# Transformer block: sliding-window attention with sinks, then gated convolutional feed-forward network

A Trainium2 kernel in Tile, and a series of changes to it. Each change is traced through the code, then its result is given.

The kernel scales the transposed input by the norm gain, splits activations and weights into high and low F32R parts, and forms each projection from three matmuls per tile pair that accumulate in one of eight named PSUM banks. Query projections run as a generator, and, after the first two, each step of it and of the first output products draws on a table of planned events that issues the scores, softmax, transposes and value products of 32 attention units. The output projection, two norms and the residual follow, then 44 feed-forward column blocks taken in 11 chunks of four, whose down products accumulate in `y` before the last norm and store. Weights arrive by DMA in the two `raw` slots and are split into eight `wh` and eight `wl` slots by the scalar and vector engines. Tracked reads and writes give the semaphores between engines, and `keep_in_program_order` fixes the order of matmuls and transposes.

## The inputs

The reference program's inputs, by name, type and shape:

~~~text
x: float32 [1, 512, 2048]
rel_bias_table: float32 [32, 32]
hgrn_lb_logits: float32 [1, 2048]
norm_g: float32 [1, 4, 2048]
ffn_w_up: float32 [1, 2048, 11264]
ffn_conv: float32 [1, 3, 11264]
ffn_w_down: float32 [1, 5632, 2048]
swa_w_in: float32 [1, 2048, 3072]
swa_w_out: float32 [1, 2048, 2048]
swa_sinks: float32 [1, 32]
diff_w_in: float32 [0, 2048, 6144]
diff_w_out: float32 [0, 2048, 2048]
diff_lambda: float32 [0, 4, 64]
diff_subln_g: float32 [0, 128]
hgrn_w_in: float32 [0, 2048, 8192]
hgrn_w_out: float32 [0, 2048, 2048]
hgrn_norm_g: float32 [0, 128]
dsa_w_in: float32 [0, 2048, 4176]
dsa_w_out: float32 [0, 2048, 2048]
~~~

## The kernel

This version passes the check below.

~~~python
import math
from contextlib import ExitStack
import numpy as np
import concourse.bass as bass
import concourse.tile as tile
from concourse import mybir
from concourse._compat import with_exitstack
from concourse.masks import make_identity
F32 = mybir.dt.float32
F32R = mybir.dt.float32r
AF = mybir.ActivationFunctionType
ALU = mybir.AluOpType
PSUM = bass.MemoryType.PSUM
DRAM = bass.MemoryType.DRAM
P = 128
D = 2048
S = 512
NT = S // P
KT = D // P
DFF = 5632
NF = DFF // P
HD = 64
NH = 32
NKV = 8
WIN = 128
NBUCK = 32
EPS = 1e-6
MASKED = -1.0e30
QH = P // 2
WK = P + QH
BLEN = 2 * P
FC = 4
ND = D // 512
@with_exitstack
def trunk(ctx, tc, xT, x, gcol, grow, table, onehot, masked, sinks, conv,
          wkv, wq, wo, wup, wdn, out):
    nc = tc.nc
    pool = lambda name, bufs, **kw: tc.tile_pool(name=name, bufs=bufs, **kw)
    const = ctx.enter_context(pool("const", 1))
    wraw = ctx.enter_context(pool("wraw", 2))
    wsp = ctx.enter_context(pool("wsp", 8))
    ps = ctx.enter_context(pool("ps", 1, space=PSUM))
    dr = ctx.enter_context(pool("dr", 1, space=DRAM))
    acts = ctx.enter_context(ExitStack())
    act = acts.enter_context(pool("act", 1))
    def bank(i):
        return ps.tile([P, 512], F32, name=f"b{i}", bufs=1)
    ah = act.tile([P, NT, KT, P], F32R, name="ah")
    al = act.tile([P, NT, KT, P], F32R, name="al")
    def split(hi, lo, src):
        nc.scalar.activation(hi, src, AF.Copy)
        nc.vector.tensor_tensor(lo, src, hi.bitcast(F32), ALU.subtract)
    def weights(dram, u):
        raw = wraw.tile([P, 1024], F32, name="raw")
        nc.sync.dma_start(raw, dram[u])
        hi = wsp.tile([P, 1024], F32R, name="wh")
        lo = wsp.tile([P, 1024], F32R, name="wl")
        split(hi, lo, raw)
        return hi, lo
    def mm(o, l, r, start, stop):
        tc.keep_in_program_order(nc.tensor.matmul(o, l, r, start=start, stop=stop))
    def flip(o, src):
        tc.keep_in_program_order(nc.tensor.transpose(o, src, ident))
    def prod(o, lhs, rhs, start, stop):
        (lh, ll), (rh, rl) = lhs, rhs
        mm(o, lh, rh, start, False)
        mm(o, lh, rl, False, False)
        mm(o, ll, rh, False, stop)
    def cols(w, k):
        return tuple(t[:, k * P:(k + 1) * P] for t in w)
    def wide(w, k):
        return tuple(t[:, k * 512:(k + 1) * 512] for t in w)
    def moving(kt, t0=0, t1=NT):
        return ah[:, t0:t1, kt, :], al[:, t0:t1, kt, :]
    def station(b, kt):
        return ah[:, b, kt, :], al[:, b, kt, :]
    def project(o, dram, u0):
        o3 = o.rearrange("p (a b) -> p a b", a=NT)
        for u in range(2):
            w = weights(dram, u0 + u)
            for k in range(8):
                kt = u * 8 + k
                prod(o3, cols(w, k), moving(kt), kt == 0, kt == KT - 1)
                yield
    def rstd(r, ss, n, work):
        v = work.tile([P, 4], F32, name="rs")
        nc.vector.tensor_scalar(v[:, 0:1], ss, 1.0 / n, EPS, ALU.mult, ALU.add)
        nc.scalar.activation(v[:, 1:2], v[:, 0:1], AF.Sqrt)
        nc.vector.reciprocal(v[:, 2:3], v[:, 1:2])
        nc.vector.scalar_tensor_tensor(v[:, 3:4], v[:, 2:3], v[:, 0:1], v[:, 2:3], ALU.mult, ALU.mult)
        nc.vector.tensor_scalar(v[:, 3:4], v[:, 3:4], -0.5, 1.5, ALU.mult, ALU.add)
        nc.vector.tensor_tensor(r, v[:, 2:3], v[:, 3:4], ALU.mult)
    warm = const.tile([P, P], F32, name="warm")
    nc.vector.memset(warm, 0.0)
    for _ in range(6):
        mm(bank(7)[:, :P], warm, warm, True, True)
    ident = const.tile([P, P], F32, name="ident")
    make_identity(nc, ident)
    gc = const.tile([P, KT], F32, name="gc")
    nc.vector.memset(gc[:, 0:1], 0.0)
    nc.scalar.activation(gc[:, 0:1], gc[:, 0:1], AF.Copy)
    sink = const.tile([P, NKV, 2], F32, name="sink")
    cw = const.tile([P, 2 * NF, 3], F32, name="cw")
    od = dr.tile([3, 2, P, NT, 512], F32, name="od")
    ed = dr.tile([NH, BLEN], F32, name="ed")
    rd = dr.tile([NT, P], F32, name="rd")
    with ExitStack() as att:
        one = att.enter_context(pool("one", 1))
        rc = one.tile([P, NT], F32, name="rc")
        rb = one.tile([P, S], F32, name="rb")
        vs = one.tile([P, NT, NKV, P], F32R, name="vs")
        kn = one.tile([P, 4, S], F32, name="kn")
        hot = one.tile([P, 2 * BLEN + NH], F32, name="hot")
        oh, mk, tb = hot[:NBUCK, :BLEN], hot[:NH, BLEN:2 * BLEN], hot[:NBUCK, 2 * BLEN:]
        pts = [one.tile([P, 2, 2, 2 * P], F32, name=f"pt{i}") for i in range(2)]
        with ExitStack() as ph:
            pa = ph.enter_context(pool("pa", 3))
            def token_half(b, h, ss):
                r = pa.tile([P, 1024], F32, name="xr")
                nc.sync.dma_start(r, x[b * P:(b + 1) * P, h * 1024:(h + 1) * 1024])
                nc.scalar.activation(r, r, AF.Square, accum_out=ss[:, h:h + 1])
                if h == 1:
                    nc.vector.tensor_tensor(ss[:, 0:1], ss[:, 0:1], ss[:, 1:2], ALU.add)
                    rstd(rc[:, b:b + 1], ss[:, 0:1], D, pa)
            def x_slice(kt, src):
                src = src.rearrange("p (a b) -> p a b", a=NT)
                nc.scalar.activation(ah[:, :, kt, :], src, AF.Copy, scale=gc[:, kt:kt + 1])
                nc.vector.scalar_tensor_tensor(al[:, :, kt, :], src, gc[:, kt:kt + 1],
                                               ah[:, :, kt, :].bitcast(F32), ALU.mult, ALU.subtract)
            pkv = [bank(i) for i in range(8)]
            ss = None
            for kt in range(KT):
                if kt == 0:
                    for h in range(2):
                        r = pa.tile([P, 512], F32, name="xs")
                        nc.sync.dma_start(r, xT[:, h * 512:(h + 1) * 512])
                        if h == 0:
                            nc.scalar.dma_start(gc, gcol)
                            w = [wsp.tile([P, 1024], F32R, name=n) for n in ("wh", "wl")]
                            raw = wraw.tile([P, 1024], F32, name="raw")
                            for c in (slice(0, 512), slice(512, 1024)):
                                nc.sync.dma_start(raw[:, c], wkv[0, :, c])
                                split(w[0][:, c], w[1][:, c], raw[:, c])
                        x_slice(h, r)
                elif kt % 2 == 0:
                    r = pa.tile([P, 1024], F32, name="xr")
                    nc.sync.dma_start(r, xT[:, kt * 512:(kt + 2) * 512])
                    for h in range(2):
                        x_slice(kt + h, r[:, h * 512:(h + 1) * 512])
                if kt:
                    w = weights(wkv, kt)
                if kt == 3:
                    for t, src in ((tb, table), (oh, onehot), (mk, masked)):
                        nc.scalar.dma_start(t, src)
                    for e in range(2):
                        nc.scalar.dma_start(sink[e * HD:(e + 1) * HD],
                                            sinks[e:e + 1].to_broadcast([HD, 2 * NKV]).rearrange("p (j g) -> p j g", g=2))
                    nc.scalar.dma_start(cw, conv)
                if 4 <= kt < 12:
                    if kt % 2 == 0:
                        ss = pa.tile([P, 2], F32, name="ss")
                    token_half((kt - 4) // 2, kt % 2, ss)
                if kt == 12:
                    nc.scalar.dma_start(rd.rearrange("b p -> p b"), rc)
                    nc.scalar.dma_start(rb, rd.rearrange("b p -> (b p)")[None, :].to_broadcast([P, S]))
                for i in range(4):
                    o3 = pkv[i].rearrange("p (a b) -> p a b", a=NT)
                    prod(o3, cols(w, i), moving(kt), kt == 0, kt == KT - 1)
                for b in range(NT):
                    prod(pkv[4 + b], station(b, kt), wide(w, 1), kt == 0, kt == KT - 1)
            for i in range(4):
                nc.vector.tensor_tensor(kn[:, i, :], pkv[i], rb, ALU.mult)
        kvp = att.enter_context(pool("kvp", 2))
        sp = att.enter_context(pool("sp", 3))
        two = att.enter_context(pool("two", 2))
        small = att.enter_context(pool("small", 4))
        nc.gpsimd.memset(pts[0], 0.0)
        nc.gpsimd.memset(pts[1], 0.0)
        for b in range(NT):
            vn = two.tile([P, 512], F32, name="qn")
            nc.vector.tensor_scalar_mul(vn, pkv[4 + b], rc[:, b:b + 1])
            v4 = vn.rearrange("p (j e d) -> p j e d", e=2, d=HD)
            t4 = vs[:, b].rearrange("p (j e) (s d) -> p j e s d", e=2, s=2)
            for e in range(2):
                nc.scalar.activation(t4[:, :, e, e, :], v4[:, :, e, :], AF.Copy)
                nc.vector.tensor_tensor(t4[:, :, e, 1 - e, :], v4[:, :, e, :],
                                        t4[:, :, e, e, :].bitcast(F32), ALU.subtract)
        xk = {}
        bias = {}
        def keys(j):
            i, e = divmod(j, 2)
            a, b = slice(e * HD, (e + 1) * HD), slice((1 - e) * HD, (2 - e) * HD)
            t = kvp.tile([P, 2, S], F32R, name="xk")
            src = kn[a, i, :]
            nc.scalar.activation(t[a, e, :], src, AF.Copy)
            nc.scalar.activation(t[b, 1 - e, :], src, AF.Copy)
            hi = t[a, e, :].bitcast(F32)
            nc.vector.tensor_tensor(t[b, e, :], src, hi, ALU.subtract)
            nc.scalar.activation(t[a, 1 - e, :], t[b, e, :].bitcast(F32), AF.Copy)
            xk[j] = t
            bias[j] = two.tile([P, 2, WK], F32, name="bias")
            for e in range(2):
                nc.scalar.dma_start(bias[j][e * HD:(e + 1) * HD],
                                    bass.AP(tensor=ed.tensor, offset=ed.offset + (4 * j + e) * BLEN,
                                            ap=[[1, HD], [2 * BLEN, 2], [1, WK]]))
        sq = {}
        def proj_q(t):
            pq = bank(t % 2)
            yield from project(pq, wq, 2 * t)
            qn = two.tile([P, S], F32, name="qn")
            nc.vector.scalar_tensor_tensor(qn, pq, HD ** -0.5, rb, ALU.mult, ALU.mult)
            s2 = sp.tile([P, 2 * NT, 2, QH], F32R, name="sq")
            for e in range(2):
                a, b = slice(e * HD, (e + 1) * HD), slice((1 - e) * HD, (2 - e) * HD)
                src = qn[a].rearrange("p (b q) -> p b q", q=QH)
                nc.scalar.activation(s2[a, :, e, :], src, AF.Copy)
                nc.vector.tensor_tensor(s2[b, :, e, :], src, s2[a, :, e, :].bitcast(F32), ALU.subtract)
            sq[t] = s2
        o32 = {}
        class Unit:
            def __init__(self, u):
                self.u = u
                self.j, self.n = divmod(u, NT)
                self.pt = pts[u % 2]
                self.th = {}
            def span(self, s):
                if self.n:
                    return QH * s, WK
                return P, QH * (s + 1)
            def scores(self, s):
                j, n = self.j, self.n
                if s == 0:
                    self.st = small.tile([P, 4, 4], F32, name="st")
                st, pt = self.st, self.pt
                k0, nk = self.span(s)
                pc = bank(2 if self.u == 31 else 2 + (2 * self.u + s + 1) % 3).rearrange("p (g k) -> p g k", g=2)
                for g in range(2):
                    q = sq[2 * j + g][:, 2 * n + s].rearrange("p e q -> p (e q)")
                    for v in range(2):
                        key = xk[j][:, v, (n - 1) * P + k0:(n - 1) * P + k0 + nk]
                        mm(pc[:, g, :nk], q, key, v == 0, v == 1)
                for g in range(2):
                    m = 2 * s + g
                    nc.vector.tensor_tensor_reduce(pt[:, s, g, k0:k0 + nk], pc[:, g, :nk],
                                                   bias[j][:, g, :nk][:, ::-1], 1.0,
                                                   sink[:, j, g:g + 1], ALU.add, ALU.max, st[:, 0, m:m + 1])
                if s == 0:
                    return
                nc.vector.tensor_scalar_mul(st[:, 1, :], st[:, 0, :], -1.0)
                for m in range(4):
                    k0, nk = self.span(m // 2)
                    p = pt[:, m // 2, m % 2, k0:k0 + nk]
                    nc.scalar.activation(p, p, AF.Exp, bias=st[:, 1, m:m + 1], accum_out=st[:, 2, m:m + 1])
                d3 = st[:, 3, :].rearrange("p (s g) -> p s g", s=2)
                nc.vector.tensor_tensor(d3, sink[:, j, None, :].to_broadcast([P, 2, 2]),
                                        st[:, 0, :].rearrange("p (s g) -> p s g", s=2), ALU.subtract)
                nc.scalar.activation(st[:, 3, :], st[:, 3, :], AF.Exp)
                nc.vector.tensor_tensor(st[:, 2, :], st[:, 2, :], st[:, 3, :], ALU.add)
                nc.vector.reciprocal(st[:, 2, :], st[:, 2, :])
                for m in range(4):
                    k0, nk = self.span(m // 2)
                    p = pt[:, m // 2, m % 2, k0:k0 + nk]
                    if m:
                        nc.vector.tensor_scalar_mul(p, p, st[:, 2, m:m + 1])
                    else:
                        nc.scalar.activation(p, p, AF.Copy, scale=st[:, 2, m:m + 1])
            def turn(self, c):
                if c == 0 and self.n == 0:
                    return
                pp = bank(5 + c)
                for m in range(4):
                    flip(pp[:, m * P:(m + 1) * P], self.pt[:, m // 2, m % 2, c * P:(c + 1) * P])
                th = two.tile([P, 512], F32R, name="th")
                tl = two.tile([P, 512], F32R, name="tl")
                split(th, tl, pp)
                self.th[c] = th, tl
            def values(self, c):
                j, n = self.j, self.n
                if c == 0 and n == 0:
                    return
                if c == 0 or n == 0:
                    self.po = bank(7)
                v = vs[:, n - 1 + c, j, :]
                for k in range(2):
                    mm(self.po, v, self.th[c][k], k == 0 and (c == 0 or n == 0), c == 1 and k == 1)
                if c == 0:
                    return
                i, e = divmod(j, 2)
                if e == 0:
                    o32[n] = two.tile([P, 512], F32, name="o32", bufs=4)
                o, po = o32[n], self.po
                a, b = slice(e * HD, (e + 1) * HD), slice((1 - e) * HD, (2 - e) * HD)
                nc.scalar.activation(o[a], po[b], AF.Copy)
                nc.vector.tensor_tensor(o[a], po[a], o[a], ALU.add)
                if e == 0:
                    return
                if i == 3:
                    hi, lo = ah[:, n, 12:16, :], al[:, n, 12:16, :]
                else:
                    hi = two.tile([P, 4, P], F32R, name="oh", bufs=1)
                    lo = two.tile([P, 4, P], F32R, name="ol", bufs=1)
                src = o.rearrange("p (s g q) -> p s g q", s=2, q=QH)
                split(hi.rearrange("p g (s q) -> p s g q", s=2), lo.rearrange("p g (s q) -> p s g q", s=2), src)
                if i < 3:
                    for v, t in enumerate((hi, lo)):
                        nc.sync.dma_start(od[i, v, :, n, :], t.bitcast(F32).rearrange("p g q -> p (g q)"))
        def reload(i):
            for v, t in enumerate((ah, al)):
                nc.sync.dma_start(t[:, :, 4 * i:4 * i + 4, :].bitcast(F32),
                                  od[i, v].rearrange("p n (g q) -> p n g q", g=4))
        d0 = {}
        uo = {}
        def first_out():
            for i in range(3):
                reload(i)
            for toks, bs in (((0, 1), (0, 1)), ((2, 3), (3, 4))):
                for b, k in zip(toks, bs):
                    d0[b] = bank(k)
                for u in range(6):
                    if u not in uo:
                        uo[u] = weights(wo, u)
                    for b in toks:
                        for k in range(2):
                            prod(d0[b], station(b, 2 * u + k), wide(uo[u], k), u + k == 0, False)
                            yield
        def fillers():
            for t in range(2, 16):
                yield from proj_q(t)
            yield from first_out()
        events = {}
        def plan(at, f, *a):
            events.setdefault(at, []).append((f, a))
        for u in range(NKV * NT):
            t = Unit(u)
            at = 32 * t.j + 6 + (8 if t.j < NKV - 1 else 6) * t.n
            if t.n == 0 and u:
                plan(at - 10, keys, t.j)
            plan(at, t.scores, 0)
            plan(at + (3 if u == 31 else 1), t.scores, 1)
            for c in range(2):
                plan(at + 11 + c, t.turn, c)
                plan(at + 18 + c, t.values, c)
        for t in range(2):
            for _ in proj_q(t):
                pass
            if t == 0:
                pe = bank(7)
                mm(pe[:NH, :BLEN], tb, oh, True, True)
                nc.vector.tensor_tensor(mk, pe[:NH, :BLEN], mk, ALU.add)
                nc.scalar.dma_start(ed, mk)
                keys(0)
        at = 0
        for _ in fillers():
            for f, a in events.pop(at, ()):
                f(*a)
            at += 1
        for k in sorted(events):
            for f, a in events[k]:
                f(*a)
    x2d = dr.tile([NT, P, D], F32, name="x2d")
    acc = ctx.enter_context(pool("acc", 1, side="right"))
    y = acc.tile([P, NT, D], F32, name="y")
    with ExitStack() as op:
        gp = op.enter_context(pool("gp", 1))
        xs = op.enter_context(pool("xs", 2))
        small = op.enter_context(pool("small2", 4))
        g1 = gp.tile([P, D], F32, name="g1")
        g2 = gp.tile([P, D], F32, name="g2")
        nc.scalar.dma_start(g1, grow[0:1, :].to_broadcast([P, D]))
        nc.scalar.dma_start(g2, grow[1:2, :].to_broadcast([P, D]))
        ss = gp.tile([P, NT, 4], F32, name="ssm")
        def evac_m(b, d, o):
            c = slice(d * 512, (d + 1) * 512)
            junk = xs.tile([P, 512], F32, name="junk")
            nc.scalar.activation(junk, o, AF.Square, accum_out=ss[:, b, d:d + 1])
            nc.vector.tensor_tensor(y[:, b, c], o, g1[:, c], ALU.mult)
        def finish_tok(b):
            s1 = small.tile([P, 4], F32, name="s1")
            nc.vector.tensor_reduce(s1[:, 0:1], ss[:, b, :], mybir.AxisListType.X, ALU.add)
            rstd(s1[:, 1:2], s1[:, 0:1], D, small)
            xt = xs.tile([P, D], F32, name="xt")
            nc.sync.dma_start(xt, x[b * P:(b + 1) * P, :])
            s2 = small.tile([P, 4], F32, name="s2")
            for h in range(2):
                c = slice(h * 1024, (h + 1) * 1024)
                nc.vector.scalar_tensor_tensor(y[:, b, c], y[:, b, c], s1[:, 1:2], xt[:, c], ALU.mult, ALU.add)
                nc.scalar.activation(xt[:, c], y[:, b, c], AF.Square, accum_out=s2[:, h:h + 1])
            nc.scalar.dma_start(x2d[b], y[:, b, :])
            nc.vector.tensor_tensor(s2[:, 2:3], s2[:, 0:1], s2[:, 1:2], ALU.add)
            rstd(s2[:, 3:4], s2[:, 2:3], D, small)
            for h in range(4):
                c = slice(h * 512, (h + 1) * 512)
                nc.vector.scalar_tensor_tensor(xt[:, c], y[:, b, c], s2[:, 3:4], g2[:, c], ALU.mult, ALU.mult)
            return xt
        xn = {}
        def turn_tok(b, kt, bks):
            if kt % 4 != 2:
                return
            h = kt // 4
            pp = bank(bks[h])
            for k in range(4):
                flip(pp[:, k * P:(k + 1) * P], xn[b][:, (4 * h + k) * P:(4 * h + k + 1) * P])
            d = (slice(None), b, slice(4 * h, 4 * h + 4))
            split(ah[d].rearrange("p a b -> p (a b)"), al[d].rearrange("p a b -> p (a b)"), pp)
        def oproj(d, o):
            for u in range(8):
                w = weights(wo, 8 * d + u)
                for b in range(NT):
                    for k in range(2):
                        kt = 2 * u + k
                        prod(o[b], station(b, kt), wide(w, k), kt == 0, kt == KT - 1)
            for b in range(NT):
                evac_m(b, d, o[b])
        w = [weights(wo, u) for u in (6, 7)]
        for b in range(NT):
            for k in range(4):
                prod(d0[b], station(b, 12 + k), wide(w[k // 2], k % 2), False, k == 3)
            evac_m(b, 0, d0[b])
        oproj(1, [bank(k) for k in (2, 5, 6, 7)])
        oproj(2, [bank(k) for k in (0, 1, 3, 4)])
        ws = [weights(wo, 24 + u) for u in range(8)]
        for b, bk in enumerate((2, 5, 6, 7)):
            o = bank(bk)
            for kt in range(KT):
                prod(o, station(b, kt), wide(ws[kt // 2], kt % 2), kt == 0, kt == KT - 1)
                if b > 1:
                    turn_tok(b - 2, kt, (0, 1, 3, 4))
            evac_m(b, 3, o)
            xn[b] = finish_tok(b)
        wu = {(h, u): weights(wup, 2 * h + u) for h in range(4) for u in range(2)}
        o = [bank(k) for k in (0, 1, 2, 5)]
        def up_part(t0, turns=()):
            for h in range(4):
                o3 = o[h].rearrange("p (a b) -> p a b", a=NT)[:, t0:t0 + 2, :]
                for kt in range(KT):
                    prod(o3, cols(wu[h, kt // 8], kt % 8), moving(kt, t0, t0 + 2), kt == 0, kt == KT - 1)
                    if h in turns:
                        turn_tok(turns[h], kt, (3, 4, 6, 7))
        up_part(0, {2: 2, 3: 3})
        up_part(2)
    ffs = ctx.enter_context(ExitStack())
    hp = ffs.enter_context(pool("hp", 6, side="right"))
    cp = ffs.enter_context(pool("cp", 2, side="right"))
    hs = {}
    def conv_half(o, f, half):
        c = cp.tile([P, S], F32, name=f"c{half}")
        w = cw[:, half * NF + f, :]
        nc.scalar.activation(c, o, AF.Copy, scale=w[:, 2:3])
        nc.vector.scalar_tensor_tensor(c[:, 1:], o[:, :S - 1], w[:, 1:2], c[:, 1:], ALU.mult, ALU.add)
        nc.vector.scalar_tensor_tensor(c[:, 2:], o[:, :S - 2], w[:, 0:1], c[:, 2:], ALU.mult, ALU.add)
        return c
    def gate(f, o):
        cg = conv_half(o[0], f, 0)
        nc.scalar.activation(cg, cg, AF.Silu)
        cv = conv_half(o[1], f, 1)
        nc.vector.tensor_tensor(cv, cg, cv, ALU.mult)
        h = hp.tile([P, 2, S], F32R, name="h")
        split(h[:, 0, :], h[:, 1, :], cv)
        hs[f] = h
    def up(f):
        o = [bank(k) for k in ((0, 1), (2, 5))[f % 2]]
        for half in range(2):
            for _ in project(o[half], wup, 4 * f + 2 * half):
                pass
        gate(f, o)
    cnt = [0]
    def dbank():
        cnt[0] += 1
        return bank((3, 4, 6, 7)[cnt[0] % 4])
    def down_mm(o, c, b, ws, ks, c0=0, n=512):
        for k in ks:
            h = hs[FC * c + k]
            lhs = tuple(h[:, v, b * P:(b + 1) * P] for v in range(2))
            rhs = tuple(t[:, c0:c0 + n] for t in wide(ws[k // 2], k % 2))
            prod(o[:, :n], lhs, rhs, k == 0, k == FC - 1)
    def down_group(c, b, d, ws, o=None, c0=0, n=512):
        if o is None:
            o = dbank()
            down_mm(o, c, b, ws, range(FC), c0, n)
        else:
            down_mm(o, c, b, ws, (FC - 1,))
        cs = slice(d * 512 + c0, d * 512 + c0 + n)
        if c == 0:
            nc.scalar.activation(y[:, b, cs], o, AF.Copy)
        else:
            nc.vector.tensor_tensor(y[:, b, cs], o[:, :n], y[:, b, cs], ALU.add)
    def wd(c, d):
        return [weights(wdn, (c * ND + d) * 2 + u) for u in range(2)]
    def down(c):
        for d in range(ND):
            ws = wd(c, d)
            for b in range(NT):
                down_group(c, b, d, ws)
    NC = NF // FC
    gate(0, o[0:2])
    gate(1, o[2:4])
    up(2)
    up(3)
    for c in range(1, NC):
        up(FC * c)
        down(c - 1)
        for k in range(1, FC):
            up(FC * c + k)
    acts.close()
    fin = ctx.enter_context(pool("fin", 1))
    small = ctx.enter_context(pool("small3", 4))
    g3 = fin.tile([P, D], F32, name="g3")
    nc.scalar.dma_start(g3, grow[2:3, :].to_broadcast([P, D]))
    x2 = [fin.tile([P, D], F32, name=f"x2_{b}") for b in range(NT)]
    for b in range(NT):
        nc.sync.dma_start(x2[b], x2d[b])
    ws = [wd(NC - 1, d) for d in range(ND)]
    for b in range(NT):
        s1 = small.tile([P, 8], F32, name="s1")
        yg = fin.tile([P, D], F32, name="yg", bufs=2)
        o = [None] * ND
        if b == 0:
            o = [dbank() for _ in range(ND)]
            for d in range(ND):
                down_mm(o[d], NC - 1, b, ws[d], range(FC - 1))
        parts = [(d, 512 * d, 512 * d + 512) for d in range(ND)]
        if b == NT - 1:
            parts[3:] = [(3, 1536, 1792), (3, 1792, 2048)]
        for n, (d, c0, c1) in enumerate(parts):
            down_group(NC - 1, b, d, ws[d], o[d], c0 % 512, c1 - c0)
            junk = fin.tile([P, 512], F32, name="junk", bufs=2)
            nc.scalar.activation(junk[:, :c1 - c0], y[:, b, c0:c1], AF.Square, accum_out=s1[:, n:n + 1])
            nc.vector.tensor_tensor(yg[:, c0:c1], y[:, b, c0:c1], g3[:, c0:c1], ALU.mult)
            if n == len(parts) - 2:
                nc.vector.tensor_reduce(s1[:, 5:6], s1[:, 0:n + 1], mybir.AxisListType.X, ALU.add)
        nc.vector.tensor_tensor(s1[:, 6:7], s1[:, 5:6], s1[:, n:n + 1], ALU.add)
        rstd(s1[:, 7:8], s1[:, 6:7], D, small)
        cuts = (0, 1024, 2048) if b < NT - 1 else (0, 768, 1280, 1664, 2048)
        for c0, c1 in zip(cuts, cuts[1:]):
            nc.vector.scalar_tensor_tensor(x2[b][:, c0:c1], yg[:, c0:c1], s1[:, 7:8], x2[b][:, c0:c1],
                                           ALU.mult, ALU.add)
            nc.sync.dma_start(out[b * P:(b + 1) * P, c0:c1], x2[b][:, c0:c1])
def _bucket_constants():
    m = np.arange(BLEN)
    dist = m - (QH - 1)
    n = np.maximum(dist, 0)
    exact = NBUCK // 2
    ratio = np.log(np.maximum(n, 1).astype(np.float32) / exact) / math.log(128 / exact)
    large = np.minimum(exact + (ratio * (NBUCK - exact)).astype(np.int32), NBUCK - 1)
    bucket = np.where(n < exact, n, large)
    live = (dist >= 0) & (dist < WIN)
    onehot = ((bucket[None, :] == np.arange(NBUCK)[:, None]) & live[None, :]).astype(np.float32)
    masked = np.broadcast_to(np.where(live, 0.0, MASKED).astype(np.float32), (NH, BLEN))
    return onehot, np.ascontiguousarray(masked)
def _stationary(w):
    k, n = w.shape
    return np.ascontiguousarray(w.reshape(2, 8, P, n // P, P).transpose(3, 0, 2, 1, 4)).reshape(n // P * 2, P, 1024)
def _moving(w, group):
    k, n = w.shape
    t = w.reshape(k // (group * P), group // 2, 2, P, n // 512, 512).transpose(0, 4, 1, 3, 2, 5)
    return np.ascontiguousarray(t).reshape(-1, P, 1024)
def _layout(x, rel_bias_table, norm_g, ffn_w_up, ffn_conv, ffn_w_down, swa_w_in, swa_w_out, swa_sinks):
    x = x[0]
    win = swa_w_in[0]
    up = ffn_w_up[0].reshape(D, 2, NF, P).transpose(0, 2, 1, 3).reshape(D, 2 * DFF)
    wo = swa_w_out[0].reshape(4, 2, 4, HD, D).transpose(0, 2, 1, 3, 4).reshape(D, D)
    onehot, masked = _bucket_constants()
    return {
        "xT": np.ascontiguousarray(x.T.reshape(KT, P, S).transpose(1, 0, 2)).reshape(P, KT * S),
        "x": np.ascontiguousarray(x),
        "gcol": np.ascontiguousarray(norm_g[0, 0].reshape(KT, P).T),
        "grow": np.ascontiguousarray(norm_g[0, 1:4]),
        "table": np.ascontiguousarray(rel_bias_table),
        "onehot": onehot,
        "masked": masked,
        "sinks": np.ascontiguousarray(swa_sinks[0].reshape(NH // 2, 2).T),
        "conv": np.ascontiguousarray(ffn_conv[0].reshape(3, 2 * NF, P).transpose(2, 1, 0)),
        "wkv": np.ascontiguousarray(win[:, D:].reshape(KT, P, 1024)),
        "wq": _stationary(win[:, :D]),
        "wo": _moving(wo, KT),
        "wup": _stationary(up),
        "wdn": _moving(ffn_w_down[0], FC),
    }
def kernel(x, rel_bias_table, hgrn_lb_logits, norm_g, ffn_w_up, ffn_conv, ffn_w_down,
           swa_w_in, swa_w_out, swa_sinks, diff_w_in, diff_w_out, diff_lambda, diff_subln_g,
           hgrn_w_in, hgrn_w_out, hgrn_norm_g, dsa_w_in, dsa_w_out):
    import concourse.bacc as bacc
    from concourse.bass_utils import run_bass_kernel_spmd
    arrays = _layout(*(np.asarray(a) for a in (x, rel_bias_table, norm_g, ffn_w_up, ffn_conv, ffn_w_down,
                                                swa_w_in, swa_w_out, swa_sinks)))
    nc = bacc.Bacc("TRN2", target_bir_lowering=False, num_devices=1, dynamic_dma_scratch_size=1024)
    args = [nc.dram_tensor(f"in_{n}", a.shape, mybir.dt.from_np(a.dtype), kind="ExternalInput").ap()
            for n, a in arrays.items()]
    args.append(nc.dram_tensor("out_0", (S, D), F32, kind="ExternalOutput").ap())
    with tile.TileContext(nc, schedule_with_timeline_sim=True) as tc:
        trunk(tc, *args)
    r = run_bass_kernel_spmd(nc, [{f"in_{n}": a for n, a in arrays.items()}], core_ids=[0])
    return r.results[0]["out_0"].reshape(1, S, D)
~~~

## The check

Each version is built for the chip and then run in the instruction-level simulator with its race detector on. The run must end, and the outputs must be finite and agree with the reference within bounds. A version can fail by a data race (a PSUM bank conflict among them), a semaphore race, a deadlock, NaN or inf, wrong values, a read of memory that it has not written, or a refusal by the build. The simulator fills memory that was never written with NaN and refuses most reads of bytes that still belong to an earlier tile. Tile gives a tile its slot at its first write; tiles of one tag take their slots in the order in which the code first writes them, while other ready work may be reordered; a deadlock over slots is found when the kernel is built.

## Change 1, to the kernel above

~~~diff
--- before.py
+++ after.py
@@ -512,29 +512,18 @@
     ws = [wd(NC - 1, d) for d in range(ND)]
     for b in range(NT):
         s1 = small.tile([P, 8], F32, name="s1")
-        yg = fin.tile([P, D], F32, name="yg", bufs=2)
-        o = [None] * ND
-        if b == 0:
-            o = [dbank() for _ in range(ND)]
-            for d in range(ND):
-                down_mm(o[d], NC - 1, b, ws[d], range(FC - 1))
-        parts = [(d, 512 * d, 512 * d + 512) for d in range(ND)]
-        if b == NT - 1:
-            parts[3:] = [(3, 1536, 1792), (3, 1792, 2048)]
-        for n, (d, c0, c1) in enumerate(parts):
-            down_group(NC - 1, b, d, ws[d], o[d], c0 % 512, c1 - c0)
+        for d in range(ND):
+            cs = slice(d * 512, (d + 1) * 512)
+            down_group(NC - 1, b, d, ws[d])
             junk = fin.tile([P, 512], F32, name="junk", bufs=2)
-            nc.scalar.activation(junk[:, :c1 - c0], y[:, b, c0:c1], AF.Square, accum_out=s1[:, n:n + 1])
-            nc.vector.tensor_tensor(yg[:, c0:c1], y[:, b, c0:c1], g3[:, c0:c1], ALU.mult)
-            if n == len(parts) - 2:
-                nc.vector.tensor_reduce(s1[:, 5:6], s1[:, 0:n + 1], mybir.AxisListType.X, ALU.add)
-        nc.vector.tensor_tensor(s1[:, 6:7], s1[:, 5:6], s1[:, n:n + 1], ALU.add)
-        rstd(s1[:, 7:8], s1[:, 6:7], D, small)
-        cuts = (0, 1024, 2048) if b < NT - 1 else (0, 768, 1280, 1664, 2048)
-        for c0, c1 in zip(cuts, cuts[1:]):
-            nc.vector.scalar_tensor_tensor(x2[b][:, c0:c1], yg[:, c0:c1], s1[:, 7:8], x2[b][:, c0:c1],
-                                           ALU.mult, ALU.add)
-            nc.sync.dma_start(out[b * P:(b + 1) * P, c0:c1], x2[b][:, c0:c1])
+            nc.scalar.activation(junk, y[:, b, cs], AF.Square, accum_out=s1[:, d:d + 1])
+            nc.vector.tensor_tensor(y[:, b, cs], y[:, b, cs], g3[:, cs], ALU.mult)
+        nc.vector.tensor_reduce(s1[:, 4:5], s1[:, 0:4], mybir.AxisListType.X, ALU.add)
+        rstd(s1[:, 5:6], s1[:, 4:5], D, small)
+        for h in range(2):
+            c = slice(h * 1024, (h + 1) * 1024)
+            nc.vector.scalar_tensor_tensor(x2[b][:, c], y[:, b, c], s1[:, 5:6], x2[b][:, c], ALU.mult, ALU.add)
+            nc.sync.dma_start(out[b * P:(b + 1) * P, c], x2[b][:, c])
 def _bucket_constants():
     m = np.arange(BLEN)
     dist = m - (QH - 1)
@@ -587,7 +576,7 @@
     args = [nc.dram_tensor(f"in_{n}", a.shape, mybir.dt.from_np(a.dtype), kind="ExternalInput").ap()
             for n, a in arrays.items()]
     args.append(nc.dram_tensor("out_0", (S, D), F32, kind="ExternalOutput").ap())
-    with tile.TileContext(nc, schedule_with_timeline_sim=True) as tc:
+    with tile.TileContext(nc) as tc:
         trunk(tc, *args)
     r = run_bass_kernel_spmd(nc, [{f"in_{n}": a for n, a in arrays.items()}], core_ids=[0])
     return r.results[0]["out_0"].reshape(1, S, D)
~~~

The change rewrites the last down-projection loop to take whole 512-column groups, scale `y` in place instead of into `yg`, store in two halves, and build without `schedule_with_timeline_sim`. Two things are to be checked: whether each `AF.Square` read of `y[:, b, cs]` precedes the in-place multiply by `g3`, and whether the slots of `wsp` and the `dbank()` banks can be granted without deadlock under default scheduling.

Inside the rewritten loop `down_group` issues the vector add that writes `y[:, b, cs]`, the scalar engine's `AF.Square` reads that slice, and `nc.vector.tensor_tensor(y[:, b, cs], y[:, b, cs], g3[:, cs], ALU.mult)` overwrites it. The tracked history on these bytes is write, read, write, so the scalar read waits for the add and the multiply waits for the read. The squares are of unscaled `y`. They fill columns 0 to 3 of `s1`, exactly what `tensor_reduce` reads, and only the `x2[b]` update takes the scaled values.

`ws` makes 4 × 2 = 8 `weights` calls, one for each of the eight `wsp` slots of `wh` and `wl`. The eight tiles before them in each tag belong to `up(42)` and `up(43)`, four calls each. Their matmuls stand earlier in the kept program order and wait on none of the new eight.

The 16 groups rotate through banks 3, 4, 6 and 7. Group m + 4 waits for group m's add, which needs only group m's matmuls and an earlier `y`. Every wait points backward in the code, so no circle closes.

Verdict: it passes the check.

Result: the version passed the check.

## Change 2, on top of change 1

~~~diff
--- before.py
+++ after.py
@@ -92,7 +92,8 @@
         nc.vector.tensor_tensor(r, v[:, 2:3], v[:, 3:4], ALU.mult)
     warm = const.tile([P, P], F32, name="warm")
     nc.vector.memset(warm, 0.0)
-    for _ in range(6):
+    nc.scalar.activation(warm[:, 0:1], warm[:, 0:1], AF.Copy)
+    for _ in range(12):
         mm(bank(7)[:, :P], warm, warm, True, True)
     ident = const.tile([P, P], F32, name="ident")
     make_identity(nc, ident)
@@ -392,16 +393,13 @@
                 c = slice(h * 512, (h + 1) * 512)
                 nc.vector.scalar_tensor_tensor(xt[:, c], y[:, b, c], s2[:, 3:4], g2[:, c], ALU.mult, ALU.mult)
             return xt
-        xn = {}
-        def turn_tok(b, kt, bks):
-            if kt % 4 != 2:
-                return
-            h = kt // 4
-            pp = bank(bks[h])
-            for k in range(4):
-                flip(pp[:, k * P:(k + 1) * P], xn[b][:, (4 * h + k) * P:(4 * h + k + 1) * P])
-            d = (slice(None), b, slice(4 * h, 4 * h + 4))
-            split(ah[d].rearrange("p a b -> p (a b)"), al[d].rearrange("p a b -> p (a b)"), pp)
+        def turn_tok(b, xt):
+            for h in range(4):
+                pp = bank(3 + h % 2)
+                for k in range(4):
+                    flip(pp[:, k * P:(k + 1) * P], xt[:, (4 * h + k) * P:(4 * h + k + 1) * P])
+                d = (slice(None), b, slice(4 * h, 4 * h + 4))
+                split(ah[d].rearrange("p a b -> p (a b)"), al[d].rearrange("p a b -> p (a b)"), pp)
         def oproj(d, o):
             for u in range(8):
                 w = weights(wo, 8 * d + u)
@@ -419,25 +417,27 @@
         oproj(1, [bank(k) for k in (2, 5, 6, 7)])
         oproj(2, [bank(k) for k in (0, 1, 3, 4)])
         ws = [weights(wo, 24 + u) for u in range(8)]
+        xn = {}
         for b, bk in enumerate((2, 5, 6, 7)):
             o = bank(bk)
             for kt in range(KT):
                 prod(o, station(b, kt), wide(ws[kt // 2], kt % 2), kt == 0, kt == KT - 1)
-                if b > 1:
-                    turn_tok(b - 2, kt, (0, 1, 3, 4))
+                if kt == 12 and b > 1:
+                    turn_tok(b - 2, xn[b - 2])
             evac_m(b, 3, o)
             xn[b] = finish_tok(b)
         wu = {(h, u): weights(wup, 2 * h + u) for h in range(4) for u in range(2)}
         o = [bank(k) for k in (0, 1, 2, 5)]
-        def up_part(t0, turns=()):
-            for h in range(4):
+        def up_part(t0, hs):
+            for h in hs:
                 o3 = o[h].rearrange("p (a b) -> p a b", a=NT)[:, t0:t0 + 2, :]
                 for kt in range(KT):
                     prod(o3, cols(wu[h, kt // 8], kt % 8), moving(kt, t0, t0 + 2), kt == 0, kt == KT - 1)
-                    if h in turns:
-                        turn_tok(turns[h], kt, (3, 4, 6, 7))
-        up_part(0, {2: 2, 3: 3})
-        up_part(2)
+        up_part(0, (0, 1, 2))
+        turn_tok(2, xn[2])
+        up_part(0, (3,))
+        turn_tok(3, xn[3])
+        up_part(2, range(4))
     ffs = ctx.enter_context(ExitStack())
     hp = ffs.enter_context(pool("hp", 6, side="right"))
     cp = ffs.enter_context(pool("cp", 2, side="right"))
@@ -467,23 +467,22 @@
     def dbank():
         cnt[0] += 1
         return bank((3, 4, 6, 7)[cnt[0] % 4])
-    def down_mm(o, c, b, ws, ks, c0=0, n=512):
+    def down_mm(o, c, b, ws, ks):
         for k in ks:
             h = hs[FC * c + k]
             lhs = tuple(h[:, v, b * P:(b + 1) * P] for v in range(2))
-            rhs = tuple(t[:, c0:c0 + n] for t in wide(ws[k // 2], k % 2))
-            prod(o[:, :n], lhs, rhs, k == 0, k == FC - 1)
-    def down_group(c, b, d, ws, o=None, c0=0, n=512):
+            prod(o, lhs, wide(ws[k // 2], k % 2), k == 0, k == FC - 1)
+    def down_group(c, b, d, ws, o=None):
         if o is None:
             o = dbank()
-            down_mm(o, c, b, ws, range(FC), c0, n)
+            down_mm(o, c, b, ws, range(FC))
         else:
             down_mm(o, c, b, ws, (FC - 1,))
-        cs = slice(d * 512 + c0, d * 512 + c0 + n)
+        cs = slice(d * 512, (d + 1) * 512)
         if c == 0:
             nc.scalar.activation(y[:, b, cs], o, AF.Copy)
         else:
-            nc.vector.tensor_tensor(y[:, b, cs], o[:, :n], y[:, b, cs], ALU.add)
+            nc.vector.tensor_tensor(y[:, b, cs], o, y[:, b, cs], ALU.add)
     def wd(c, d):
         return [weights(wdn, (c * ND + d) * 2 + u) for u in range(2)]
     def down(c):
@@ -512,9 +511,14 @@
     ws = [wd(NC - 1, d) for d in range(ND)]
     for b in range(NT):
         s1 = small.tile([P, 8], F32, name="s1")
+        o = [None] * ND
+        if b == 0:
+            o = [dbank() for _ in range(ND)]
+            for d in range(ND):
+                down_mm(o[d], NC - 1, b, ws[d], range(FC - 1))
         for d in range(ND):
             cs = slice(d * 512, (d + 1) * 512)
-            down_group(NC - 1, b, d, ws[d])
+            down_group(NC - 1, b, d, ws[d], o[d])
             junk = fin.tile([P, 512], F32, name="junk", bufs=2)
             nc.scalar.activation(junk, y[:, b, cs], AF.Square, accum_out=s1[:, d:d + 1])
             nc.vector.tensor_tensor(y[:, b, cs], y[:, b, cs], g3[:, cs], ALU.mult)
~~~

The change lengthens the warm-up, transposes each token block in one `turn_tok` call through banks 3 and 4, and starts the first four final down groups early, one in each of four banks. Two things are to be checked: whether `turn_tok` rewrites a token's `ah` and `al` only between their old and new readers, and whether each `dbank()` partial sum survives until `down_group` adds its last `k`.

Token `b - 2` is last read as `station(b - 2, kt)` in iteration `b - 2`, and `turn_tok(b - 2, xn[b - 2])` is called at `kt == 12` of iteration `b`. Its splits into `ah[d]` and `al[d]` are tracked as writes after those reads. Tokens 0 and 1 are therefore turned in iterations 2 and 3, ahead of `up_part(0, (0, 1, 2))`, whose `moving(kt, 0, 2)` reads only them. Tokens 2 and 3 are turned before `up_part(2, range(4))` reads them. Banks 3 and 4 stay clear of the open groups, which use 2, 5, 6, 7 and later 0, 1, 2, 5.

For `b == 0`, four consecutive `dbank()` calls return four different banks among 3, 4, 6 and 7. Each receives `k` = 0 to 2, nine matmuls of which only the first has `start`. `down_group` then adds `k` = 3 without `start`. The Trainium skill's page "PSUM — Partial Sum Buffer" states that a starting matmul clears the written bits only of its own 2 KiB bank, so each partial sum stays. The fifth `dbank()` call names the bank of `o[0]`, and its first write waits for the add that reads `o[0]`.

Verdict: it passes the check.

Result: the version passed the check.

## Change 3, on top of change 2

~~~diff
--- before.py
+++ after.py
@@ -92,8 +92,7 @@
         nc.vector.tensor_tensor(r, v[:, 2:3], v[:, 3:4], ALU.mult)
     warm = const.tile([P, P], F32, name="warm")
     nc.vector.memset(warm, 0.0)
-    nc.scalar.activation(warm[:, 0:1], warm[:, 0:1], AF.Copy)
-    for _ in range(12):
+    for _ in range(6):
         mm(bank(7)[:, :P], warm, warm, True, True)
     ident = const.tile([P, P], F32, name="ident")
     make_identity(nc, ident)
@@ -128,6 +127,15 @@
                 nc.scalar.activation(ah[:, :, kt, :], src, AF.Copy, scale=gc[:, kt:kt + 1])
                 nc.vector.scalar_tensor_tensor(al[:, :, kt, :], src, gc[:, kt:kt + 1],
                                                ah[:, :, kt, :].bitcast(F32), ALU.mult, ALU.subtract)
+            r = pa.tile([P, 1024], F32, name="xr")
+            oh, mk, tb = r[:NBUCK, :BLEN], r[:NH, BLEN:2 * BLEN], r[:NBUCK, 2 * BLEN:2 * BLEN + NH]
+            nc.scalar.dma_start(tb, table)
+            nc.scalar.dma_start(oh, onehot)
+            nc.scalar.dma_start(mk, masked)
+            pe = bank(7)
+            mm(pe[:NH, :BLEN], tb, oh, True, True)
+            nc.vector.tensor_tensor(mk, pe[:NH, :BLEN], mk, ALU.add)
+            nc.scalar.dma_start(ed, mk)
             pkv = [bank(i) for i in range(8)]
             ss = None
             for kt in range(KT):
@@ -136,12 +144,7 @@
                         r = pa.tile([P, 512], F32, name="xs")
                         nc.sync.dma_start(r, xT[:, h * 512:(h + 1) * 512])
                         if h == 0:
-                            nc.scalar.dma_start(gc, gcol)
-                            w = [wsp.tile([P, 1024], F32R, name=n) for n in ("wh", "wl")]
-                            raw = wraw.tile([P, 1024], F32, name="raw")
-                            for c in (slice(0, 512), slice(512, 1024)):
-                                nc.sync.dma_start(raw[:, c], wkv[0, :, c])
-                                split(w[0][:, c], w[1][:, c], raw[:, c])
+                            w = weights(wkv, 0)
                         x_slice(h, r)
                 elif kt % 2 == 0:
                     r = pa.tile([P, 1024], F32, name="xr")
@@ -150,9 +153,7 @@
                         x_slice(kt + h, r[:, h * 512:(h + 1) * 512])
                 if kt:
                     w = weights(wkv, kt)
-                if kt == 3:
-                    for t, src in ((tb, table), (oh, onehot), (mk, masked)):
-                        nc.scalar.dma_start(t, src)
+                if kt == 1:
                     for e in range(2):
                         nc.scalar.dma_start(sink[e * HD:(e + 1) * HD],
                                             sinks[e:e + 1].to_broadcast([HD, 2 * NKV]).rearrange("p (j g) -> p j g", g=2))
@@ -197,7 +198,7 @@
             nc.scalar.activation(t[b, 1 - e, :], src, AF.Copy)
             hi = t[a, e, :].bitcast(F32)
             nc.vector.tensor_tensor(t[b, e, :], src, hi, ALU.subtract)
-            nc.scalar.activation(t[a, 1 - e, :], t[b, e, :].bitcast(F32), AF.Copy)
+            nc.vector.tensor_tensor(t[a, 1 - e, :], src, hi, ALU.subtract)
             xk[j] = t
             bias[j] = two.tile([P, 2, WK], F32, name="bias")
             for e in range(2):
@@ -261,10 +262,7 @@
                 for m in range(4):
                     k0, nk = self.span(m // 2)
                     p = pt[:, m // 2, m % 2, k0:k0 + nk]
-                    if m:
-                        nc.vector.tensor_scalar_mul(p, p, st[:, 2, m:m + 1])
-                    else:
-                        nc.scalar.activation(p, p, AF.Copy, scale=st[:, 2, m:m + 1])
+                    nc.vector.tensor_scalar_mul(p, p, st[:, 2, m:m + 1])
             def turn(self, c):
                 if c == 0 and self.n == 0:
                     return
@@ -340,16 +338,11 @@
             plan(at + (3 if u == 31 else 1), t.scores, 1)
             for c in range(2):
                 plan(at + 11 + c, t.turn, c)
-                plan(at + 18 + c, t.values, c)
+                plan(at + 17 + c, t.values, c)
+        keys(0)
         for t in range(2):
             for _ in proj_q(t):
                 pass
-            if t == 0:
-                pe = bank(7)
-                mm(pe[:NH, :BLEN], tb, oh, True, True)
-                nc.vector.tensor_tensor(mk, pe[:NH, :BLEN], mk, ALU.add)
-                nc.scalar.dma_start(ed, mk)
-                keys(0)
         at = 0
         for _ in fillers():
             for f, a in events.pop(at, ()):
@@ -433,9 +426,9 @@
                 o3 = o[h].rearrange("p (a b) -> p a b", a=NT)[:, t0:t0 + 2, :]
                 for kt in range(KT):
                     prod(o3, cols(wu[h, kt // 8], kt % 8), moving(kt, t0, t0 + 2), kt == 0, kt == KT - 1)
-        up_part(0, (0, 1, 2))
+        up_part(0, (0, 1))
         turn_tok(2, xn[2])
-        up_part(0, (3,))
+        up_part(0, (2, 3))
         turn_tok(3, xn[3])
         up_part(2, range(4))
     ffs = ctx.enter_context(ExitStack())
@@ -464,20 +457,13 @@
                 pass
         gate(f, o)
     cnt = [0]
-    def dbank():
+    def down_group(c, b, d, ws):
+        o = bank((3, 4, 6, 7)[cnt[0] % 4])
         cnt[0] += 1
-        return bank((3, 4, 6, 7)[cnt[0] % 4])
-    def down_mm(o, c, b, ws, ks):
-        for k in ks:
+        for k in range(FC):
             h = hs[FC * c + k]
             lhs = tuple(h[:, v, b * P:(b + 1) * P] for v in range(2))
             prod(o, lhs, wide(ws[k // 2], k % 2), k == 0, k == FC - 1)
-    def down_group(c, b, d, ws, o=None):
-        if o is None:
-            o = dbank()
-            down_mm(o, c, b, ws, range(FC))
-        else:
-            down_mm(o, c, b, ws, (FC - 1,))
         cs = slice(d * 512, (d + 1) * 512)
         if c == 0:
             nc.scalar.activation(y[:, b, cs], o, AF.Copy)
@@ -511,14 +497,9 @@
     ws = [wd(NC - 1, d) for d in range(ND)]
     for b in range(NT):
         s1 = small.tile([P, 8], F32, name="s1")
-        o = [None] * ND
-        if b == 0:
-            o = [dbank() for _ in range(ND)]
-            for d in range(ND):
-                down_mm(o[d], NC - 1, b, ws[d], range(FC - 1))
         for d in range(ND):
             cs = slice(d * 512, (d + 1) * 512)
-            down_group(NC - 1, b, d, ws[d], o[d])
+            down_group(NC - 1, b, d, ws[d])
             junk = fin.tile([P, 512], F32, name="junk", bufs=2)
             nc.scalar.activation(junk, y[:, b, cs], AF.Square, accum_out=s1[:, d:d + 1])
             nc.vector.tensor_tensor(y[:, b, cs], y[:, b, cs], g3[:, cs], ALU.mult)
~~~

The change builds `ed` at the start from an `xr` tile, loads the first `wkv` block through `weights`, moves `keys(0)` and `values` earlier, and computes the second low part in `keys` on the vector engine. Two things are to be checked: whether `t[a, 1 - e, :]` equals the low part in `t[b, e, :]`, and whether `gc` holds all of `gcol` before `x_slice` reads it.

In `keys`, `hi` is `t[a, e, :].bitcast(F32)`, written by the first `AF.Copy` of `src`, and `t[b, e, :]` receives `src` minus `hi`. The new line `nc.vector.tensor_tensor(t[a, 1 - e, :], src, hi, ALU.subtract)` has the same two inputs, operation and F32R output, so both slices hold the same low part.

`gc` has 16 columns. The diff deletes `nc.scalar.dma_start(gc, gcol)` along with the half loads under `if h == 0:`. The writers that remain are `nc.vector.memset(gc[:, 0:1], 0.0)` and the `AF.Copy` on that same column. At `kt == 0` the loop over `h` first calls `x_slice(0, r)`, which scales by column 0: written, but zero. It then calls `x_slice(1, r)`, whose activation takes `scale=gc[:, kt:kt + 1]` with `kt` = 1. Those 128 values were never stored, and the read is refused there.

The zero column is a second fault, since it empties slice 0 of `ah` and `al`. It would show only when outputs are compared, and the refused read ends the run before that.

Verdict: it reads memory that it has not written, or goes out of bounds.

Result: the version read memory that it had not written, or went out of bounds.

~~~text
RuntimeError: Attempt to read data for sbuf tensor gc_93 (id: 10) accessed memory that's uninitialized
~~~
